# A change to a kernel

A Trainium2 kernel in Tile. Each change is traced through the code before it is run; then its result is given, and at the end why.

## The inputs

From the reference program:

~~~python
D_MODEL = 1024
BATCH = 1
SEQ = 512
DEPTH = 1
ATTN_HEADS = 8
ATTN_HEAD_DIM = 64
ATTN_WIDTH = ATTN_HEADS * ATTN_HEAD_DIM
KV_RANK = 256
IDX_HEADS = 8
IDX_DIM = 64
TOPK_MAX = 256
ATTN_QBLOCK = 64
N_BUCKETS = 32
MAX_DISTANCE = 128
SSM_HEADS = 16
SSM_HEAD_DIM = 64
SSM_INNER = SSM_HEADS * SSM_HEAD_DIM
SSM_GROUPS = 2
SSM_STATE = 128
CONV_WIDTH = 4
CONV_CH = SSM_INNER + 2 * SSM_GROUPS * SSM_STATE
SSD_CHUNK = 128
N_EXPERTS = 32
TOP_K = 4
D_EXPERT = D_MODEL
SWIGLU_LIMIT = 7.0
SWIGLU_ALPHA = 1.702
MOE_BLOCK = 128
EPS = 1e-6
SPLIT_SIZES = (ATTN_WIDTH, KV_RANK, IDX_HEADS * IDX_DIM, IDX_DIM, IDX_HEADS, SSM_INNER, CONV_CH, SSM_HEADS, 2 * D_MODEL)
D_IN = sum(SPLIT_SIZES)
kernel_name = 'hybrid_dsa_ssd_moe_adaln'
~~~

The reference program's inputs, by name, type and shape:

~~~text
x: float32 [1, 512, 1024]
c: float32 [1, 1024]
rel_bias: float32 [32, 8]
w_ada: float32 [1, 1024, 6144]
b_ada: float32 [1, 6144]
norm_mix: float32 [1, 1024]
norm_ffn: float32 [1, 1024]
w_in: float32 [1, 1024, 5976]
kv_norm: float32 [1, 256]
w_kv_up: float32 [1, 256, 1024]
q_norm: float32 [1, 64]
k_norm: float32 [1, 64]
idx_k_ln_w: float32 [1, 64]
idx_k_ln_b: float32 [1, 64]
w_attn_o: float32 [1, 512, 1024]
conv_w: float32 [1, 4, 1536]
conv_b: float32 [1, 1536]
dt_bias: float32 [1, 16]
a_log: float32 [1, 16]
d_skip: float32 [1, 16]
ssm_norm: float32 [1, 1024]
w_ssm_o: float32 [1, 1024, 1024]
w_out: float32 [1, 1024, 1024]
w_router: float32 [1, 1024, 32]
b_router: float32 [1, 32]
w_gu: float32 [1, 32, 1024, 2048]
b_gu: float32 [1, 32, 2048]
w_dn: float32 [1, 32, 1024, 1024]
b_dn: float32 [1, 32, 1024]
~~~

## The kernel

This version passes the check below. Parts that the changes do not touch are left out, as marked.

~~~python
import math
from contextlib import ExitStack
import numpy as np
import concourse.bacc as _bacc
import concourse.bass as bass
import concourse.tile as tile
from concourse import mybir
from concourse.bass_utils import run_bass_kernel_spmd
F32 = mybir.dt.float32
F32R = mybir.dt.float32r
BF = mybir.dt.bfloat16
I32 = mybir.dt.int32
U32 = mybir.dt.uint32
AF = mybir.ActivationFunctionType
OP = mybir.AluOpType
# ... lines 16 to 18 left out
P = 128
L = 512
NT = L // P
D = 1024
KD = D // P
NE = 32
FE = 1024
# ... lines 26 to 31 left out
ALPHA = 1.702
SILU7 = 7.0 * ALPHA / (1.0 + math.exp(-7.0 * ALPHA))
TBL = 640
# ... lines 35 to 46 left out
def _constants():
# ... lines 48 to 61 left out
    hot = (np.arange(32)[:, None] == bkt[None, :]).astype(np.float32)
    return cst, hot
def _layout(i):
    cst, hot = _constants()
# ... lines 66 to 79 left out
    b_gu = i["b_gu"][0]
# ... lines 81 to 107 left out
        self.tiles, self.n = tiles, n
    def __getitem__(self, i):
        return self.tiles[i[1] // self.n][i[0], i[1] % self.n, i[2]]
def program(tc, A, dbg=None, upto=99):
    nc = tc.nc
    V, S, T, G = nc.vector, nc.scalar, nc.tensor, nc.gpsimd
# ... lines 114 to 116 left out
    with ctx:
        con = ctx.enter_context(tc.tile_pool(name="con", bufs=1))
        stm = ctx.enter_context(tc.tile_pool(name="stm", bufs=1))
# ... lines 120 to 138 left out
        aux = con.tile([P, NT, NE, 6], BF, name="aux")
# ... lines 140 to 143 left out
        sel2 = con.tile([P, 2, NE], F32R, name="sel2")
# ... lines 145 to 149 left out
        def load(src, n=2048, pool=None):
            raw = (pool or stm).tile([P, 2048], F32, name="raw", tag="raw", bufs=RAW)
            nc.sync.dma_start(raw[:, 0:n], src)
            return raw
        def split(raw, n=2048, pin=False):
            hi = stm.tile([P, 2048], F32R, name="whi", tag="whi", bufs=HI)
            lo = stm.tile([P, 2048], F32R, name="wlo", tag="wlo", bufs=LO)
            S.activation(hi[:, 0:n], raw[:, 0:n], AF.Copy)
            i = V.tensor_tensor(lo[:, 0:n], raw[:, 0:n], hi[:, 0:n].bitcast(F32), op=OP.subtract)
            if pin:
                tc.keep_in_program_order(i)
            return hi, lo
        RAW, HI, LO, RAW2, HI2, R2, RAWP, EARLY = 2, 2, 2, 6, 2, 6, 1, 4
# ... lines 163 to 167 left out
        TAIL, CUT = 2, True
# ... lines 169 to 177 left out
        with ExitStack() as c1:
            W = c1.enter_context(tc.tile_pool(name="W", bufs=1))
            ps = c1.enter_context(tc.tile_pool(name="ps", bufs=2, space=PSUM))
            WB = ctx.enter_context(tc.tile_pool(name="WB", bufs=1, side="right"))
            c0 = ExitStack()
# ... lines 183 to 185 left out
            def halves():
# ... lines 187 to 249 left out
            hot = big("F1", [32, TBL])
# ... lines 251 to 322 left out
            def tok(p, xT, t, w, cols_, nk=KD, c0=0, step=None):
                hi, lo = w
                step = step or cols_
# ... lines 326 to 331 left out
            def chan(p, xT, w, c0, nk=KD, step=256):
                hi, lo = w
# ... lines 334 to 338 left out
            chunk = dict(L=A["w_in"][2], K0=A["w_kv"][0], Q0=A["w_in"][3], Q1=A["w_in"][4])
# ... lines 340 to 343 left out
            loaded, parted = [], []
# ... lines 345 to 503 left out
            def head_T(xq, which, b0):
                for b in range(2):
# ... lines 506 to 508 left out
                    S.activation((qT if which == 0 else kT)[:, b0 + b, :], p2, AF.Identity, bias=0.0,
                                 scale=qk_gain[:, which:which + 1])
# ... lines 511 to 547 left out
            def mod_load():
                ji = next(mods, None)
                if ji is not None:
                    raw = W.tile([P, 1024], F32, name="rawp", tag="rawp", bufs=RAWP)
# ... lines 552 to 636 left out
            def inner(g):
                p = pt("ss", (P, NT, P))
                for c in range(NT):
                    cs = slice(c * P, (c + 1) * P)
# ... lines 641 to 660 left out
            def ssd_sum(i):
# ... lines 662 to 664 left out
                for c in range(NT):
                    cs = slice(c * P, (c + 1) * P)
                    for h, r, lm, ca in two_:
                        T.matmul(yp[r, cs], xdt[:, c, h * 64:(h + 1) * 64], lm[:, c, :], start=True, stop=(c == 0))
                    for h, r, lm, ca in two_ if c else ():
                        T.matmul(yp[r, cs], sts[:, slot[g][c - 1], (h % 8) * 64:(h % 8 + 1) * 64],
# ... lines 671 to 673 left out
            def gate_chunk(j):
                w = weights()
                stg = r4((P, 2, L))
                for b in range(2):
# ... lines 678 to 681 left out
                    S.activation(stg[:, b, :], p, AF.Tanh, scale=0.5)
# ... lines 683 to 700 left out
            def att_logits(qt, h0):
# ... lines 702 to 704 left out
                pair = [(h, slice((h % 2) * 64, (h % 2) * 64 + 64), pt("at")) for h in (h0, h0 + 1)]
# ... lines 706 to 711 left out
            def weighed(qt, h, n, p):
# ... lines 713 to 717 left out
                S.activation(e[:, 0:n], e[:, 0:n], AF.Exp, bias=mx, accum_out=atts[qt][1][:, h:h + 1])
                atts[qt, h] = e
            def att_sum(qt, h0):
# ... lines 721 to 723 left out
                for h in (h0, h0 + 1):
# ... lines 725 to 729 left out
                    S.activation(eTs[-1][:, 0:n], p2[:, 0:n], AF.Copy)
# ... lines 731 to 734 left out
                if h0 == 6:
                    V.reciprocal(den, den)
                    V.tensor_tensor(atall[:, qt], acc.rearrange("p (h d) -> p h d", d=64),
                                    den[:, :, None].to_broadcast([P, 8, 64]), op=OP.mult)
            def att_T(qt):
# ... lines 740 to 743 left out
                hilo(aT[:, 0, :, qt * P:(qt + 1) * P], aT[:, 1, :, qt * P:(qt + 1) * P],
                     p2.rearrange("p (b q) -> p b q", q=P))
            sqs = {}
            def z_part(j, b):
# ... lines 748 to 754 left out
                S.activation(th, p, AF.Tanh, scale=0.5)
# ... lines 756 to 772 left out
            def group_scale(ct):
                g = ct // 4
                if ct % 4 == 0:
                    sqs["p"] = p = pt("sy")
                    for t in range(NT):
                        T.transpose(p[:, t * P:(t + 1) * P], sqs["r"][:, 2 * t + g:2 * t + g + 1].to_broadcast([P, P]), ident)
                yv = yD[:, ct, :]
                V.scalar_tensor_tensor(yv, yv, ssmn[:, ct:ct + 1], sqs["p"], op0=OP.mult, op1=OP.mult)
                S.activation(yhi[:, ct, :], yv, AF.Copy)
                V.tensor_tensor(ylo[:, ct, :], yv, yhi[:, ct, :].bitcast(F32), op=OP.subtract)
            atall = big("V", [P, NT, 8, 64])
            sg = big("SC", [P, 2, L])
            yhi = big("C", [P, KD, L], F32R)
# ... lines 786 to 792 left out
            aT, ylo = big("A", [P, 2, 4, L], F32R), halves()
# ... lines 794 to 797 left out
            say("aT", aT.bitcast(F32), [P, 2, 4, L])
            if upto < 2:
                return
            c0.close()
            M1 = ctx.enter_context(tc.tile_pool(name="M1", bufs=1, side="right", reuse_waits="tile"))
# ... lines 803 to 810 left out
            turn = [0, 0]
            ahead = []
            def mload():
                src = next(order, None)
                if src is None:
                    return
                i = turn[0] % (RAW2 + 2 + RAW)
                turn[0] += 1
                if i >= RAW2 + 2:
                    raw = load(src)
                else:
# ... lines 822 to 825 left out
                    raw = pool.tile([P, 2048], F32, name=name, tag=name, bufs=n)
                    nc.sync.dma_start(raw, src)
                ahead.append(raw)
            def first_split(pin):
                turn[1] += 1
                raw = ahead.pop(0)
                hi = stm.tile([P, 2048], F32R, name="whi", tag="whi", bufs=HI)
                lo = stm.tile([P, 2048], F32R, name="wlo", tag="wlo", bufs=LO)
                n = 2048 // PIECES
                for c in range(0, 2048, n):
                    cs = slice(c, c + n)
                    S.activation(hi[:, cs], raw[:, cs], AF.Copy)
                    V.tensor_tensor(lo[:, cs], raw[:, cs], hi[:, cs].bitcast(F32), op=OP.subtract)
                return hi, lo
            def biases(pool, name, n, temp, queue=nc.sync):
                b = pool.tile([P, n // 2], F32R, name=name)
                for c0 in range(0, n // 2, 512):
                    raw, tmp = temp([P, 512], F32), temp([P, 512], F32R)
                    for r in range(0, P, 32):
                        c = c0 + r // 64 * (n // 2)
                        queue.dma_start(raw[r:r + 32, :], A[name][:, c:c + 512])
                    V.tensor_scalar(raw[64:P], raw[64:P], 1.0, None, op0=OP.add)
                    S.activation(b[:, c0:c0 + 512], raw, AF.Copy)
                    S.activation(tmp, raw, AF.Copy)
                    for r in (32, 96):
                        rows_ = slice(r, r + 32)
                        V.tensor_tensor(b[rows_, c0:c0 + 512], raw[rows_], tmp[rows_].bitcast(F32), op=OP.subtract)
                return b
            bias = {}
            def shares():
                tc.keep_in_program_order(V.tensor_tensor(gates, og, mskb, op=OP.mult))
                gs = M1.tile([P, NT], F32, name="gs")
                V.tensor_reduce(gs, gates, axis=AX.X, op=OP.add)
                V.reciprocal(gs, gs)
                V.tensor_tensor(gates, gates, gs[:, :, None].to_broadcast([P, NT, NE]), op=OP.mult)
                V.tensor_copy(aux[:, :, :, 3], gates)
                V.tensor_tensor(og, gates, aux[:, :, :, 3], op=OP.subtract)
                V.tensor_copy(aux[:, :, :, 4], og)
                V.tensor_tensor(og, og, aux[:, :, :, 4], op=OP.subtract)
                V.tensor_copy(aux[:, :, :, 5], og)
                say("gates", gates, [P, NT, NE])
            def one_hot(pool, e):
                hot = pool.tile([P, NT, P], BF, name="hot", tag="hot", bufs=1 if pool is M1 else 2)
                tc.keep_in_program_order(
                    V.tensor_tensor(hot, iota[:, None, :].to_broadcast([P, NT, P]),
                                    rankm[:, :, e:e + 1].to_broadcast([P, NT, P]), op=OP.is_equal))
                return hot
            mix = _Parts([], 2)
            rest = list(range(NS, KD))
            mT = None
            for half in range(2):
                wa = weights()
                if half < RAW2 - 4:
                    mload()
                for j2 in range(2):
                    stg = r4((P, 2, L))
                    nc.sync.dma_start(stg, gd[2 * half + j2])
                    if MIX[2 * half + j2]:
                        mod_step()
                    for b in range(2):
                        p = pt("mm")
                        chan(p, (aT[:, 0], aT[:, 1]), wa, (2 * j2 + b) * P, nk=4, step=512)
                        if rest:
                            group_scale(rest.pop(0))
                        if b == 0:
                            q = 2 * half + j2
                            while rest and rest[0] < 2 * q + 2:
                                group_scale(rest.pop(0))
                            mix.tiles.append(big(f"D{q}", [P, 2, L]))
                        V.scalar_tensor_tensor(mix[:, 4 * half + 2 * j2 + b, :], stg[:, b, :], 1.0, p, op0=OP.add, op1=OP.mult)
            if BGU == 0:
                bias["b_gu"] = biases(M1, "b_gu", 2 * FE, r2)
            half_ = con.tile([P, 1], F32, name="half")
            V.memset(half_, 0.5)
            for j in range(4):
                mload()
                w = weights()
                if BGU == j + 1:
                    bias["b_gu"] = biases(M1, "b_gu", 2 * FE, r2)
                if j == 0:
                    mT = big("A", [P, KD, L], F32R), _Parts([], 2)
# ... lines 907 to 938 left out
            wr = big("K", [P, KD, NE])
# ... lines 940 to 942 left out
            bfc = con.tile([P, KD], F32, name="bfc")
# ... lines 944 to 953 left out
            def mixed_out(t, j, w):
                p = pt("mm")
                tok(p[:, 0:256], mT, t, w, 256)
                js = slice(j * 256, (j + 1) * 256)
# ... lines 958 to 962 left out
                xT = {}
# ... lines 964 to 967 left out
                def turned():
# ... lines 969 to 971 left out
                    xT[0] = r2((P, 256))
                    S.activation(xT[0], p[:, 0:256], AF.Copy)
                def routed():
                    for b in range(2):
                        k = 2 * j + b
                        T.matmul(plg[t][0:NE, 0:P], wr[:, k, :], xT[0][:, b * P:(b + 1) * P],
                                 start=(k == 0), stop=(k == KD - 1))
                    if j == 3:
                        largest(t)
                stages = [squared, turned, routed] + [lambda: second_norm(t)] * (j == 3)
                due.extend((item[0] + d, f) for d, f in zip(LATE, stages))
                item[0] += 1
            item, due = [0], []
            def turn_due(end=False):
                due.sort(key=lambda d: d[0])
                while due and (end or due[0][0] < item[0]):
                    due.pop(0)[1]()
            rxs = {}
            def second_norm(t):
# ... lines 991 to 996 left out
                V.tensor_scalar(y.bitcast(I32), s1[:, 3:4].bitcast(I32), 1, None, op0=OP.logical_shift_right)
                V.tensor_scalar(y.bitcast(I32), y.bitcast(I32), -1.0, float(0x5E3759DF - (1 << 31)), op0=OP.mult, op1=OP.add)
                for i in range(3):
                    V.scalar_tensor_tensor(d, y, s1[:, 1 + i:2 + i], y, op0=OP.mult, op1=OP.mult)
                    V.scalar_tensor_tensor(y, d, 3.0, y, op0=OP.subtract, op1=OP.mult)
                rxs[t] = y
                hx = xas.pop(t)
                i = V.scalar_tensor_tensor(hx, hx, y, bf, op0=OP.mult, op1=OP.add)
                if HPIN:
                    tc.keep_in_program_order(i)
                (nc.sync if t == NT - 1 else G).dma_start(h2d[t * P:(t + 1) * P, :], hx)
            def largest(t):
                lt = sm([NE, P], name="lt")
                S.activation(lt, plg[t][0:NE, 0:P], AF.Copy)
# ... lines 1011 to 1013 left out
                if LPIN:
                    tc.keep_in_program_order(i)
# ... lines 1016 to 1019 left out
                V.tensor_scalar(og[:, t, :], lg[:, t, :], mx8[:, t, 0:1], None, op0=OP.subtract)
# ... lines 1021 to 1026 left out
            for k in range(KD):
                T.matmul(p[0:NE, 0:1], wr[:, k, :], bfc[:, k:k + 1], start=(k == 0), stop=(k == KD - 1))
# ... lines 1029 to 1031 left out
            T.matmul(p[:, 0:NE], cc.to_broadcast([NE, P]), ident[0:NE, 0:NE], start=True, stop=True)
# ... lines 1033 to 1036 left out
            for t in range(NT):
                V.memset(aux[:, t, :, 0], float(t))
            V.memset(aux[:, :, :, 2], 1.0)
            V.tensor_copy(aux[:, :, :, 1], cst[:, 5 * P:5 * P + 1, None].to_broadcast([P, NT, NE]))
            ws = [weights(), weights()]
            for t in range(NT):
                xas[t] = r4() if t % 2 else W.tile([P, D], F32, name="rawp", tag="rawp", bufs=RAWP)
                for j in (2, 3):
                    mixed_out(t, j, ws[j - 2])
# ... lines 1046 to 1048 left out
            for _ in range(SPLITS[0]):
                parted.append(first_split(PINS))
            turn_due(True)
            for _ in range(SPLITS[1]):
                parted.append(first_split(PINS))
# ... lines 1054 to 1056 left out
            pr = pt("ss", (P, NT, NE))
            for t in range(NT):
                for u in range(t):
                    T.matmul(pr[:, t, :], oneb, mskb[:, u, :], start=(u == 0), stop=False)
                T.matmul(pr[:, t, :], trib, mskb[:, t, :], start=(t == 0), stop=True)
            pc = pt("ss")
            for t in range(NT):
                T.matmul(pc[:, 0:NE], oneb, mskb[:, t, :], start=(t == 0), stop=(t == NT - 1))
            cnt = M1.tile([P, NE], F32, name="cnt")
            V.tensor_copy(cnt, pc[:, 0:NE])
            V.scalar_tensor_tensor(rankm, pr, 1.0, mskb, op0=OP.add, op1=OP.mult)
            hot0 = one_hot(M1, 0)
            say("rankm", rankm, [P, NT, NE])
        if upto < 3:
            return
        def block_parts(M, mp, nbuf):
            def mt(shape, dt=F32, name="t", bufs=None):
                return M.tile(list(shape), dt, name=name, tag=name, bufs=bufs or nbuf)
            def picked(hots, name, bufs, c):
                n = len(hots)
                p = mp.tile([P, 512], F32, name=name, tag=name, bufs=bufs)[:, 0:3 * n].rearrange("p (e c) -> p e c", c=3)
                for i, (hot, aux_of) in enumerate(hots):
                    for t in range(NT):
                        T.matmul(p[:, i, :], hot[:, t, :], aux_of(t)[:, c:c + 3], start=(t == 0), stop=(t == NT - 1))
# ... lines 1081 to 1098 stand in the diff
            def transposed(src, name, split_=True, b=None, into=None, scale=1.0):
                if into is None:
                    hi = mt([P, KD, P], F32R if split_ else F32, name=name + "h", bufs=nbuf)
                    lo = mt([P, KD, P], F32R, name=name + "l", bufs=nbuf) if split_ else None
                else:
                    hi, lo = into
                for b in range(2) if b is None else (b,):
                    p = mp.tile([P, 4, P], F32, name="tr", tag="tr", bufs=2)
                    for k in range(4):
                        T.transpose(p[:, k, :], src[:, (4 * b + k) * P:(4 * b + k + 1) * P], ident)
                    S.activation(hi[:, 4 * b:4 * b + 4, :], p, AF.Copy, scale=scale)
                    if split_ and scale == 1.0:
                        V.tensor_tensor(lo[:, 4 * b:4 * b + 4, :], p, hi[:, 4 * b:4 * b + 4, :].bitcast(F32),
                                        op=OP.subtract)
                    elif split_:
                        V.scalar_tensor_tensor(lo[:, 4 * b:4 * b + 4, :], p, scale,
                                               hi[:, 4 * b:4 * b + 4, :].bitcast(F32), op0=OP.mult, op1=OP.subtract)
                return hi, lo
            def gated(act, p):
                S.activation(act, p, AF.Silu, scale=ALPHA)
            def upped(u, p, act):
                V.tensor_scalar(u, p, 8.0, -6.0, op0=OP.min, op1=OP.max)
                V.scalar_tensor_tensor(act, act, SILU7, u, op0=OP.min, op1=OP.mult)
# ... lines 1122 to 1128 stand in the diff
            def msplit(raw, pin=False):
                turn[1] += 1
                if turn[1] > 12 * NE - TAIL:
                    hi = stm.tile([P, 2048], F32R, name="whi", tag="whi", bufs=HI)
                    lo = stm.tile([P, 2048], F32R, name="wlo", tag="wlo", bufs=LO)
                    for c in range(0, 2048, 512):
                        cs = slice(c, c + 512)
                        S.activation(hi[:, cs], raw[:, cs], AF.Copy)
                        V.tensor_tensor(lo[:, cs], raw[:, cs], hi[:, cs].bitcast(F32), op=OP.subtract)
                    return hi, lo
                if (turn[1] - 1) % (HI + HI2) < HI:
                    return split(raw, pin=pin or turn[1] <= EARLY)
                hi = M.tile([P, 2048], F32R, name="mhi", tag="mhi", bufs=HI2)
                lo = M.tile([P, 2048], F32R, name="mlo", tag="mlo", bufs=HI2)
                S.activation(hi, raw, AF.Copy)
                i = V.tensor_tensor(lo, raw, hi.bitcast(F32), op=OP.subtract)
                if pin:
                    tc.keep_in_program_order(i)
# ... lines 1147 to 1168 stand in the diff
                    half, c = divmod(c0, b.shape[1])
                    T.matmul(p, sel2[:, half, e:e + 1].to_broadcast([P, P]), b[:, c:c + 512], start=True, stop=False)
                for i in range(2):
                    hi, lo = weights()
                    for k in range(4):
                        ws, kk = slice(k * 512, (k + 1) * 512), 4 * i + k
                        T.matmul(p, x[0][:, kk, :], hi[:, ws], start=(b is None and kk == 0), stop=False)
# ... lines 1176 to 1183 stand in the diff
                q, gi, si = slots(hots)
                for i, e in enumerate(es):
                    info[e] = gi[:, i:i + 1], si[:, i:i + 1], (hots, q, i)
            def gates_of(es):
                hots, q, _ = info[es[0]][2]
                gate = share(hots, q)
                for i, e in enumerate(es):
                    info[e] = *info[e][0:2], gate[:, i:i + 1]
            def gather(e):
                xg = mt([P, D], name="xg", bufs=2)
                G.indirect_dma_start(out=xg, out_offset=None, in_=h2d,
                                     in_offset=bass.IndirectOffsetOnAxis(ap=info[e][0], axis=0))
                return xg
            def down(e, aT, y, n):
                ns = slice(n * 512, (n + 1) * 512)
                p = three(aT, None, e, n * 512, "dn", 2)
                V.scalar_tensor_tensor(y[:, ns], p, info[e][2], gf[:, ns], op0=OP.mult, op1=OP.mult)
            spare = {}
            def sized(name):
                return spare[name].pop(0) if spare[name] else mt([P, D], name=name, bufs=2 if name == "y" else 1)
            def shared_biases():
                b = mt([P, KD, P], F32R, name="ah").rearrange("p k c -> p (k c)")
                raw = sized("y")
                for r in range(0, 96, 32):
                    G.dma_start(raw[r:r + 32, :], A["b_dn"])
                V.memset(raw[96:P, :], 0.0)
                S.activation(b, raw, AF.Copy)
                V.tensor_tensor(b[32:64, :], raw[32:64, :], b[32:64, :].bitcast(F32), op=OP.subtract)
                gg = mt([P, 2, NT, P], F32R, name="al")
                gc, gT = gg[:, 0].rearrange("p t (a e) -> p t a e", e=NE), gg[:, 1]
                V.memset(gc[:, :, 3, :].bitcast(F32), 0.0)
                for a in range(2):
                    V.tensor_copy(gc[:, :, a, :], gates)
                V.tensor_tensor(gc[:, :, 2, :], gates, gc[:, :, 0, :].bitcast(F32), op=OP.subtract)
                p = mp.tile([P, NT, P], F32, name="tr", tag="tr", bufs=2)
                for t in range(NT):
                    T.transpose(p[:, t, :], gg[:, 0, t, :].bitcast(F32), ident)
                S.activation(gT, p, AF.Copy)
                return gT, b
            def shared_down(t, gT, b):
                y = sized("y")
                for n in range(2):
                    ns = slice(n * 512, (n + 1) * 512)
                    p = mp.tile([P, 512], F32, name="dn", tag="dn", bufs=2)
                    T.matmul(p, gT[:, t, :], b[:, ns], start=True, stop=True)
                    V.tensor_tensor(y[:, ns], p, gf[:, ns], op=OP.mult)
                G.dma_start(out[t * P:(t + 1) * P, :], y, accum_op=OP.add)
            route([0])
            xg = gather(0)
            gf = mt([P, D], name="gf", bufs=1)
            spare.update(act=[mt([P, FE], name="act", bufs=1)], y=[mt([P, D], name="y", bufs=2) for _ in range(2)])
# ... lines 1235 to 1309 stand in the diff
            with tc.For_i(0, nb):
                gf = ot([P, D], name="ogf")
                nc.sync.dma_start(gf, _bcast(modd[3:4, :], D))
                ob = ot([32, 2 * FE], name="obgu")
                nc.sync.dma_start(ob, A["b_gu"])
                V.tensor_scalar(ob[:, FE:], ob[:, FE:], 1.0, None, op0=OP.add)
                le, ev, sel = ot([P, NE], name="le"), ot([P, 4], name="ev"), ot([P, NE], name="sel")
                V.tensor_scalar(le, cum, bc, None, op0=OP.is_le)
                V.tensor_reduce(ev[:, 0:1], le, axis=AX.X, op=OP.add)
                V.tensor_tensor(le, le, more, op=OP.mult)
                V.tensor_reduce(ev[:, 1:2], le, axis=AX.X, op=OP.add)
                V.tensor_tensor(ev[:, 2:3], bc, ev[:, 1:2], op=OP.subtract)
                V.tensor_scalar(ev[:, 2:3], ev[:, 2:3], 1.0, 128.0, op0=OP.add, op1=OP.mult)
                V.tensor_scalar(ev[:, 3:4], ev[:, 0:1], 1.0, None, op0=OP.add)
                V.tensor_scalar(sel, iota[:, 0:NE], ev[:, 3:4], None, op0=OP.is_equal)
                sb = sel[:, None, :].to_broadcast([P, NT, NE])
                tm = ot([P, NT, NE], name="tm")
                rk = ot([P, NT, 1], name="rk")
                gt = ot([P, NT, 1], name="gt")
                V.tensor_tensor(tm, rankm, sb, op=OP.mult)
                V.tensor_reduce(rk[:, :, 0], tm, axis=AX.X, op=OP.add)
                V.tensor_scalar(rk[:, :, 0], rk[:, :, 0], ev[:, 2:3], None, op0=OP.subtract)
                V.tensor_tensor(tm, gates, sb, op=OP.mult)
                V.tensor_reduce(gt[:, :, 0], tm, axis=AX.X, op=OP.add)
                ax = ot([P, NT, 6], BF, name="ax")
                V.tensor_copy(ax[:, :, 0:3], aux[:, :, 0, 0:3])
                for i in range(3):
                    V.tensor_copy(ax[:, :, 3 + i], gt[:, :, 0])
                    if i < 2:
                        V.tensor_tensor(gt[:, :, 0], gt[:, :, 0], ax[:, :, 3 + i], op=OP.subtract)
                hot = ot([P, NT, P], BF, name="hot")
                V.tensor_tensor(hot, iota[:, None, :].to_broadcast([P, NT, P]), rk.to_broadcast([P, NT, P]),
                                op=OP.is_equal)
                hots = [(hot, lambda t: ax[:, t, :])]
                q, gi, si = slots(hots)
                gate = share(hots, q)
                xg = ot([P, D], name="xg")
                G.indirect_dma_start(out=xg, out_offset=None, in_=h2d,
                                     in_offset=bass.IndirectOffsetOnAxis(ap=gi[:, 0:1], axis=0))
                xT, _ = transposed(xg, "x", False)
                eh = ot([32, 1], name="eh")
                V.tensor_tensor(eh, cst[0:32, 5 * P + 3:5 * P + 4], ev[0:32, 0:1], op=OP.is_equal)
                def wide(src, per, c):
                    row = O.tile([P, 1], I32, name="row", tag="row", bufs=2)
                    V.tensor_scalar(ev[:, 3:4], ev[:, 0:1], float(per * P), float(c * P), op0=OP.mult, op1=OP.add)
                    V.tensor_tensor(row, ev[:, 3:4], cst[:, 5 * P:5 * P + 1], op=OP.add)
                    raw = O.tile([P, 2048], F32, name="oraw", tag="oraw", bufs=4)
                    G.indirect_dma_start(out=raw, out_offset=None, in_=src,
                                         in_offset=bass.IndirectOffsetOnAxis(ap=row[:, :1], axis=0))
                    return raw
                def four(p, x, src, per, c, b, c0):
                    if b is not None:
                        T.matmul(p, eh.to_broadcast([32, P]), b[:, c0:c0 + 512], start=True, stop=False)
                    for i in range(2):
                        w = wide(src.rearrange("c p n -> (c p) n"), per, c + i)
                        for k in range(4):
                            kk = 4 * i + k
                            T.matmul(p, x[:, kk, :], w[:, k * 512:(k + 1) * 512], start=(b is None and kk == 0),
                                     stop=(kk == KD - 1))
                act = ot([P, FE], name="act")
                for f in range(2):
                    fs = slice(f * 512, (f + 1) * 512)
                    u = ot([P, 512], name="u")
                    pg, pu = (op.tile([P, 512], F32, name="gu", tag="gu", bufs=2) for _ in range(2))
                    four(pg, xT, A["w_gu"], 8, 4 * f, ob, f * 512)
                    gated(act[:, fs], pg)
                    four(pu, xT, A["w_gu"], 8, 4 * f + 2, ob, FE + f * 512)
                    upped(u, pu, act[:, fs])
                aT, _ = transposed(act, "a", False, scale=1.0 / ALPHA)
                y = ot([P, D], name="y")
                for n in range(2):
                    p = op.tile([P, 512], F32, name="dn", tag="dn", bufs=2)
                    four(p, aT, A["w_dn"], 4, 2 * n, None, n * 512)
                    ns = slice(n * 512, (n + 1) * 512)
                    V.scalar_tensor_tensor(y[:, ns], p, gate, gf[:, ns], op0=OP.mult, op1=OP.mult)
                put(y, si)
                V.tensor_scalar(bc, bc, 1.0, None, op0=OP.add)
_INS = [("cst", (128, 680)), ("hot", (32, 640)), ("x", (512, 1024)), ("cols", (128, 114)), ("rel", (32, 8)),
# ... lines 1388 to 1390 left out
        ("w_gu", (256, 128, 2048)), ("w_dn", (128, 128, 2048)), ("b_gu", (32, 2048)), ("b_dn", (32, 1024))]
# ... lines 1392 to 1400 left out
~~~

## The check

Each version is built for the chip and then run in the instruction-level simulator with its race detector on. The run must end, and the outputs must be finite and agree with the reference within bounds. A version can fail by a data race, a semaphore race, a deadlock, NaN or inf, wrong values, a read of memory that it has not written, or a refusal by the build. The simulator fills memory that was never written with NaN and refuses most reads of bytes that still belong to an earlier tile. Tile gives a tile its slot at its first write; tiles of one tag take their slots in the order in which the code first writes them, while other ready work may be reordered; a deadlock over slots is found when the kernel is built. The race detector takes semaphore waits and drains, with what follows from them, as order. Queue order serves between TensorE's matmuls and transposes, except in the row-tile case below; on another engine it does not order a compute instruction's write after an earlier compute instruction's read, whatever the distance. It also counts as data races, when nothing orders them, two engines on one PSUM bank and 32-partition quadrant, reads included; two matmuls from different row tiles of one tiling mode into one bank and quadrant; and two Pool instructions in which different Q7 cores both read or both write the same 16 partitions, the cores being counted from each operand's start partition. A wait on an engine's compute instruction covers its earlier compute instructions. Most reads of SBUF or PSUM bytes last written under another tensor's name are refused, padding included.

## Change 1, to the kernel above

~~~diff
--- before.py
+++ after.py
@@ -1081,18 +1081,21 @@
                 return p.rearrange("p e c -> p c e")
             def slots(hots):
                 n = len(hots)
-                q = mt([P, 8, n], name="q")
+                q = mt([P, 8, n], name="q", bufs=nbuf + 1)
                 V.tensor_copy(q[:, 0:3, :], picked(hots, "mi", 1, 0))
-                gi, si = mt([P, n], I32, name="gi"), mt([P, n], I32, name="si")
+                return rows_of(q, n)
+            def rows_of(q, n):
+                gi, si = mt([P, n], I32, name="gi", bufs=nbuf + 1), mt([P, n], I32, name="si", bufs=nbuf + 1)
                 V.scalar_tensor_tensor(q[:, 6], q[:, 0], 128.0, q[:, 1], op0=OP.mult, op1=OP.add)
                 V.tensor_copy(gi, q[:, 6])
                 V.tensor_scalar(q[:, 7], q[:, 2], cm512, c512, op0=OP.mult, op1=OP.add)
                 V.tensor_tensor(si, q[:, 6], q[:, 7], op=OP.add)
                 return q, gi, si
             def share(hots, q):
-                n = len(hots)
-                gate = mt([P, n], name="gate")
                 V.tensor_copy(q[:, 3:6, :], picked(hots, "dn", 2, 3))
+                return share_of(q, len(hots))
+            def share_of(q, n):
+                gate = mt([P, n], name="gate", bufs=nbuf + 1)
                 V.tensor_tensor(gate, q[:, 3], q[:, 4], op=OP.add)
                 V.tensor_tensor(gate, gate, q[:, 5], op=OP.add)
                 return gate
@@ -1122,7 +1125,15 @@
             def put(y, si, out=out):
                 G.indirect_dma_start(out=out, out_offset=bass.IndirectOffsetOnAxis(ap=si, axis=0), in_=y,
                                      in_offset=None, compute_op=OP.add)
-            return slots, share, transposed, gated, upped, put
+            def all_picked(p, i, hot, aux_of):
+                for t in range(NT):
+                    T.matmul(p[:, i, :], hot[:, t, :], aux_of(t), start=(t == 0), stop=(t == NT - 1))
+            def all_of(p, n):
+                q = mt([P, 8, n], name="q", bufs=nbuf + 1)
+                V.tensor_copy(q[:, 0:6, :], p.rearrange("p e c -> p c e"))
+                q, gi, si = rows_of(q, n)
+                return gi, si, share_of(q, n)
+            return slots, share, transposed, gated, upped, put, all_picked, all_of
         with ExitStack() as c2:
             M = c2.enter_context(tc.tile_pool(name="M", bufs=1, reuse_waits="tile"))
             mp = c2.enter_context(tc.tile_pool(name="mp", bufs=1, space=PSUM, reuse_waits="tile"))
@@ -1147,22 +1158,18 @@
                 return hi, lo
             def mt(shape, dt=F32, name="t", bufs=2):
                 return M.tile(list(shape), dt, name=name, tag=name, bufs=bufs)
-            held = []
             def refill(pin=False):
                 if ahead:
                     parted.append(msplit(ahead.pop(0), pin))
                 mload()
             def weights():
-                if len(held) != 1:
-                    refill()
-                if held:
-                    held.pop()
+                refill()
                 return parted.pop(0)
             more, cum = (M1.tile([P, NE], F32, name=n_) for n_ in ("more", "cum"))
             nbt = M1.tile([P, 1], I32, name="nbt")
             for _ in range(RAW):
                 mload()
-            slots, share, transposed, gated, upped, put = block_parts(M, mp, 2)
+            slots, share, transposed, gated, upped, put, all_picked, all_of = block_parts(M, mp, 2)
             def three(x, b, e, c0, tag, bufs):
                 p = mp.tile([P, 512], F32, name=tag, tag=tag, bufs=bufs)
                 if b is not None:
@@ -1176,8 +1183,8 @@
                         T.matmul(p, x[0][:, kk, :], lo[:, ws], start=False, stop=False)
                         T.matmul(p, x[1][:, kk, :], hi[:, ws], start=False, stop=(kk == KD - 1))
                 return p
-            groups = {0: [1, 2]}
-            groups.update({e: list(range(e + 2, min(e + 6, NE))) for e in range(1, NE - 2, 4)})
+            groups = {0: [1, 2, 3]}
+            groups.update({e: list(range(e + 3, min(e + 7, NE))) for e in range(1, NE - 3, 4)})
             info = {}
             def route(es):
                 hots = [(hot0 if e == 0 else one_hot(M, e), lambda t, e=e: aux[:, t, e, :]) for e in es]
@@ -1235,75 +1242,115 @@
             parted += [msplit(ahead.pop(0)) for _ in range(EARLY - sum(SPLITS))]
             tc.keep_in_program_order(G.dma_start(gf, _bcast(modd[3:4, :], D)))
             xT_next = transposed(xg, "x")
-            prev = None
-            for e in range(NE + 1):
-                if e < NE:
-                    xT = xT_next
+            xT = xT_next
+            route(groups[0])
+            xg = gather(1)
+            act = sized("act")
+            aT = None
+            for f in range(2):
+                fs = slice(f * 512, (f + 1) * 512)
+                u = mt([P, 512], name="u", bufs=1)
+                gated(act[:, fs], three(xT, bias["b_gu"], 0, f * 512, "gu", 3))
+                if f == 0:
+                    shares()
+                    gates_of([0])
+                    gates_of(groups[0])
+                upped(u, three(xT, bias["b_gu"], 0, FE + f * 512, "gu", 3), act[:, fs])
+                if f == 0:
+                    shared = shared_biases()
+                    xT_next = transposed(xg, "x")
+                    xg = gather(2)
+                else:
+                    for t in range(NT):
+                        shared_down(t, *shared)
+                aT = transposed(act, "a", b=f, into=aT, scale=1.0 / ALPHA)
+            few = mt([P, NE], name="few", bufs=1)
+            tc.keep_in_program_order(V.tensor_scalar(more, cnt, 128.5, None, op0=OP.is_gt))
+            for lim in (256.5, 384.5):
+                V.tensor_scalar(few, cnt, lim, None, op0=OP.is_gt)
+                V.tensor_tensor(more, more, few, op=OP.add)
+            V.tensor_copy(cum, more)
+            for d in (1, 2, 4, 8, 16):
+                V.tensor_copy(few, cum)
+                V.tensor_tensor(cum[:, d:], few[:, d:], few[:, 0:NE - d], op=OP.add)
+            V.tensor_copy(nbt, cum[:, NE - 1:NE])
+            def chunk(p, x, i, start):
+                hi, lo = parted.pop(0)
+                for k in range(4):
+                    ws, kk = slice(k * 512, (k + 1) * 512), 4 * i + k
+                    T.matmul(p, x[0][:, kk, :], hi[:, ws], start=(start and kk == 0), stop=False)
+                    T.matmul(p, x[0][:, kk, :], lo[:, ws], start=False, stop=False)
+                    T.matmul(p, x[1][:, kk, :], hi[:, ws], start=False, stop=(kk == KD - 1))
+            def group(x, e, c0, take):
+                if c0 is None:
+                    p = mp.tile([P, 512], F32, name="dn", tag="dn", bufs=2)
+                else:
+                    p = mp.tile([P, 512], F32, name="gu", tag="gu", bufs=3)
+                    b = bias["b_gu"]
+                    half, c = divmod(c0, b.shape[1])
+                    T.matmul(p, sel2[:, half, e:e + 1].to_broadcast([P, P]), b[:, c:c + 512], start=True, stop=False)
+                for i in range(2):
+                    chunk(p, x, i, c0 is None)
+                    if i:
+                        take(p)
+                    refill()
+            routing = []
+            def hot_step():
+                if routing:
+                    routing.pop(0)()
+            def routed(es):
+                p = mp.tile([P, 512], F32, name="mi", tag="mi", bufs=1)[:, 0:6 * len(es)].rearrange("p (e c) -> p e c", c=6)
+                hots = {}
+                def step(i):
+                    if i:
+                        all_picked(p, i - 1, hots.pop(i - 1), lambda t: aux[:, t, es[i - 1], :])
+                    if i < len(es):
+                        hots[i] = one_hot(M, es[i])
+                def end():
+                    gi, si, gate = all_of(p, len(es))
+                    for i, e in enumerate(es):
+                        info[e] = gi[:, i:i + 1], si[:, i:i + 1], gate[:, i:i + 1]
+                return [lambda i=i: step(i) for i in range(len(es) + 1)] + [end]
+            with tc.manual_schedule(engines={mybir.EngineType.PE, mybir.EngineType.DVE, mybir.EngineType.Activation}):
+                for e in range(1, NE + 1):
+                    prev, xT, aT = aT, xT_next, None
+                    if e < NE:
+                        act = sized("act")
+                        xT_next = None
+                    y = sized("y")
                     if e in groups:
-                        route(groups[e])
-                        if e:
-                            gates_of(groups[e])
-                    if e == 0:
-                        xg = gather(1)
-                    act = sized("act")
-                if prev is not None:
-                    y = sized("y")
-                if CUT and e == NE:
-                    halves_ = M.tile([P, 2], I32, name="halves")
+                        routing += routed(groups[e])
+                    if e == NE:
+                        halves_ = M.tile([P, 2], I32, name="halves")
+                        for f in range(2):
+                            V.tensor_scalar(halves_[:, f:f + 1], info[e - 1][1], 2.0, float(f), op0=OP.mult, op1=OP.add)
                     for f in range(2):
-                        V.tensor_scalar(halves_[:, f:f + 1], info[e - 1][1], 2.0, float(f), op0=OP.mult, op1=OP.add)
-                aT = None
-                for f in range(2):
-                    fs = slice(f * 512, (f + 1) * 512)
+                        fs = slice(f * 512, (f + 1) * 512)
+                        if e < NE:
+                            group(xT, e, f * 512, lambda p: gated(act[:, fs], p))
+                            hot_step()
+                            u = mt([P, 512], name="u", bufs=1)
+                            group(xT, e, FE + f * 512, lambda p: upped(u, p, act[:, fs]))
+                            if e + 1 < NE:
+                                xT_next = transposed(xg, "x", b=f, into=xT_next)
+                            hot_step()
+                        group(prev, e - 1, None, lambda p: V.scalar_tensor_tensor(
+                            y[:, fs], p, info[e - 1][2], gf[:, fs], op0=OP.mult, op1=OP.mult))
+                        if e < NE:
+                            aT = transposed(act, "a", b=f, into=aT, scale=1.0 / ALPHA)
+                            hot_step()
+                        else:
+                            put(y[:, fs], halves_[:, f:f + 1], out.rearrange("r (h c) -> (r h) c", h=2))
+                        if f and e + 2 < NE:
+                            xg = gather(e + 2)
                     if e < NE:
-                        u = mt([P, 512], name="u", bufs=1)
-                        gated(act[:, fs], three(xT, bias["b_gu"], e, f * 512, "gu", 3))
-                        if e + f == 0:
-                            shares()
-                            gates_of([0])
-                            gates_of(groups[0])
-                        last = (e, f) == (NE - 1, 1)
-                        if last:
-                            held.extend("no")
-                        upped(u, three(xT, bias["b_gu"], e, FE + f * 512, "gu", 3), act[:, fs])
-                        if last:
-                            refill(True)
-                            aT = transposed(act, "a", b=f, into=aT, scale=1.0 / ALPHA)
-                    if e + f == 0:
-                        shared = shared_biases()
-                    if (e, f) == (0, 1):
-                        for t in range(NT):
-                            shared_down(t, *shared)
-                    if prev is not None:
-                        down(e - 1, prev, y, f)
-                        if CUT and e == NE:
-                            put(y[:, fs], halves_[:, f:f + 1], out.rearrange("r (h c) -> (r h) c", h=2))
-                    if (e, f) == (1, 0):
-                        few = mt([P, NE], name="few", bufs=1)
-                        tc.keep_in_program_order(V.tensor_scalar(more, cnt, 128.5, None, op0=OP.is_gt))
-                        for lim in (256.5, 384.5):
-                            V.tensor_scalar(few, cnt, lim, None, op0=OP.is_gt)
-                            V.tensor_tensor(more, more, few, op=OP.add)
-                        V.tensor_copy(cum, more)
-                        for d in (1, 2, 4, 8, 16):
-                            V.tensor_copy(few, cum)
-                            V.tensor_tensor(cum[:, d:], few[:, d:], few[:, 0:NE - d], op=OP.add)
-                        V.tensor_copy(nbt, cum[:, NE - 1:NE])
-                    if e + 1 < NE and f == 0:
-                        xT_next = transposed(xg, "x")
-                        if e + 2 < NE:
-                            xg = gather(e + 2)
-                    if e < NE and not last:
-                        aT = transposed(act, "a", b=f, into=aT, scale=1.0 / ALPHA)
-                if prev is not None and not (CUT and e == NE):
-                    put(y, info[e - 1][1])
-                prev = aT
+                        put(y, info[e - 1][1])
         with ExitStack() as c3:
             O = c3.enter_context(tc.tile_pool(name="O", bufs=1))
             op = c3.enter_context(tc.tile_pool(name="op", bufs=1, space=PSUM))
             def ot(shape, dt=F32, name="t"):
                 return O.tile(list(shape), dt, name=name, tag=name, bufs=1)
-            slots, share, transposed, gated, upped, put = block_parts(O, op, 1)
+            slots, share, transposed, gated, upped, put, all_picked, all_of = block_parts(O, op, 1)
             bc = ot([P, 1], name="bc")
             V.memset(bc, 0.0)
             nb = nc.values_load(nbt[0:1, 0:1], min_val=0, max_val=12)
~~~

### Trace

1. The hunks in order.
   - `slots`/`share` are divided into `rows_of` and `share_of`. Tags `q`, `gi`, `si`, `gate` go from nbuf to nbuf + 1 slots.
   - `all_picked` and `all_of` are added: six columns per expert into one PSUM tile, and one copy to `q[:, 0:6, :]`.
   - `held` is dropped, so `weights()` is always `refill()` and then `parted.pop(0)`.
   - `groups` becomes {0: [1,2,3], 1: [4..7], 5: [8..11], ...}.
   - Expert 0 is unrolled ahead of the loop, and the `few`/`cum` block moves there.
   - Experts 1..32 run under `tc.manual_schedule` for PE, DVE and Activation, through `group`, `chunk` and `hot_step`. Among the tags touched are whi/wlo, mhi/mlo, gu, dn, tr, mi, hot. The special handling with `last`, `held.extend("no")` and `refill(True)` is removed.

2. Routing columns. `all_picked` writes `p[:, i, :]` with 6 columns; `aux[:, t, e, :]` has 6. For 4 experts that is 24 fp32 columns, inside one bank of tag `mi`. Each expert's four matmuls (t = 0..3) run with nothing of the same tile between them, start at t = 0. A later expert's start clears the bits of the bank, but the earlier group is complete and its data stays, as the Trainium skill's page on PSUM states. `q` is [P, 8, n]: 0:6 are copied in, then 6 and 7 are written by `rows_of`. `share_of` reads 3..5. All are written before they are read.

3. Is expert info ready for each gather? Group 0 gives 1, 2, 3 before the loop. At e=1 `routing` gets 4 steps plus a final pick plus `end`, which is 6. `hot_step` runs three times per f, six per e, so `end` runs at e=1, f=1, after the last transpose. `gather(3)` follows, and `gather(4)` comes at e=2. At e=5 experts 8..11 are routed, and `gather(8)` comes at e=6. The last group is e=25 with [28..31]. Late binding: `step(i)` binds `i=i`, and `all_picked` calls its lambda immediately. `take` is also called immediately, so `y`, `fs` and `info[e - 1]` hold the right values.

4. Activations. Before the loop `xT_next` is expert 1 and `xg` is expert 2. At e=1, `xT_next = None`, f=0 writes k 0..3 and f=1 writes k 4..7 of expert 2's tile; `gather(3)` comes after both. At e=31 no transpose of x takes place. PSUM: gu 3 + dn 2 + mi 1 + tr 2 = 8 banks, as before.

5. Weight splits, early. `EARLY` is 4, so 4 splits stand in `parted` as expert 0 starts. Expert 0 has 4 calls of `three` with 2 chunks each: split 5, chunk 1, ..., split 12, chunk 8. This part stands outside the manual schedule, so PE work of chunk 1 may go ahead while split 5 waits for its slot.
   Entering the loop: splits done 12, chunks done 8. In `group`, chunk n comes first, then `refill()` makes split n+4.

6. Middle trip. Chunk 9 is followed by split 13: (13-1) % 4 = 0 < 2, so whi. The whi sequence is 1, 2, 5, 6, 9, 10, 13, so split 13 takes the slot of split 9, whose matmuls have just been issued. Splits 15 and 16 take mhi from 11 and 12. In general split n+4 takes the slots of split n, and program order holds on PE, Activation and Vector.

7. Does the rotation hold to the end? `msplit` has `if turn[1] > 12 * NE - TAIL:`, with NE = 32 and TAIL = 2, hence for splits 383 and 384. They use `whi`/`wlo` of `stm`, where 382 % 4 = 2 and 383 % 4 = 3 would have given mhi. The two previous whi users are 381 (380 % 4 = 0) and 382 (1). So with HI = 2 slots, 383 needs the slot of 381 and 384 the slot of 382, only two splits back.

8. Where do these stand in the order? Chunks: 8 for expert 0, then 12 per trip for e = 1..31, giving 8 + 372 = 380 at the end of e=31. Chunks 381..384 are e=32's down product of expert 31. Split 383 follows chunk 379, and split 384 follows chunk 380; both are in the `group(prev, e - 1, None, ...)` call of e=31, f=1.
   The next line is `aT = transposed(act, "a", b=f, into=aT, scale=1.0 / ALPHA)` with f=1.

9. Can split 383 proceed? Its `S.activation(hi[:, cs], raw[:, cs], AF.Copy)` waits for the matmuls of chunk 381. Those read `x[0][:, 0..3]` and `x[1][:, 0..3]`, made at f=0. On PE, between 380 and 381 are only the transposes of `act` for b=1; their source was finished by `upped`, and the `tr` tiles by earlier readers. If the fixed order is per engine, chunk 381 is reachable and 383 goes through. If the fixed order were across the three engines, even 383 would be stuck, since 381 is written after it.

10. Can split 384 proceed? Its Activation copy writes the slot of split 382, and so waits for the matmuls of chunk 382. With i=1 these are kk = 4..7 of `prev`, expert 31's `aT`, b=1 half. That half of `hi` is written by `S.activation(hi[:, 4 * b:4 * b + 4, :], p, AF.Copy, scale=scale)` on Activation, behind split 384's copies in the manual order. The low half is written on Vector by `V.scalar_tensor_tensor(lo...)`, which reads that `hi` and also stands behind split 384's subtract.
    Cycle: split 384 copy → chunk 382 → activation of `aT` b=1 → (Activation order) split 384 copy.

11. Does anything break the cycle? `wlo` has LO = 2 and the same users, so no. The old code withheld refills near the end through `held` and made the last with `refill(True)`, and ran without the manual order on these engines, so the transpose copy could go ahead. Both are gone. `TAIL, CUT = 2, True` is untouched. Later overrides of `HI` or `TAIL` would be in left-out lines, and none is printed. Does the count 384 hold? `12 * NE` chunks equals 8 + 372 + 4, so `refill()` does have a source for 384 after chunk 380.

12. Remaining place: `halves_` and the two halves of `put` at e=32 read `info[31][1]`, written at e=25. `si` has 3 slots and no later group, so it is valid.

13. Weighing. Routing, transposes and PSUM use close. The tail splits, sent to whi with two slots, need chunk 382 to be done, and chunk 382 needs an Activation instruction fixed behind them. With the order held on Activation this occurs on every schedule, and slot assignment would meet it at build time. The expected outcome is a deadlock over slots; the doubt is how strictly the manual schedule holds the order.

Verdict before the run: it deadlocks (chance of passing: 8 in 100).

### Result

The version deadlocked.

~~~text
DeadlockException: Deadlock detected!
Tile whi_14574 (needed by I-14576, InstActivation from kernel.py::1147) is waiting for a slot of tag 'whi' (without tag= or offset=, a tile's tag is its name) of pool 'stm' (bufs=2); all of that tag's slots are held by whi_14534, whi_14551.
If the tiles on a line above must be live at the same time, raise bufs= for their tag or give some of them another tag.
  line 1444, in kernel: with tile.TileContext(nc) as tc:
~~~

## Trying a fix

Step 10 found it. whi_14574, needed by I-14576, is split 384's tile; whi_14534 and whi_14551, filling bufs=2 of tag whi in stm, are splits 382 and 383. The tail must instead follow the mhi rotation, whose slots chunks 379 and 380 have already released.

~~~diff
--- before.py
+++ after.py
@@ -1141,6 +1141,6 @@
                 turn[1] += 1
                 if turn[1] > 12 * NE - TAIL:
-                    hi = stm.tile([P, 2048], F32R, name="whi", tag="whi", bufs=HI)
-                    lo = stm.tile([P, 2048], F32R, name="wlo", tag="wlo", bufs=LO)
+                    hi = M.tile([P, 2048], F32R, name="mhi", tag="mhi", bufs=HI2)
+                    lo = M.tile([P, 2048], F32R, name="mlo", tag="mlo", bufs=HI2)
                     for c in range(0, 2048, 512):
                         cs = slice(c, c + 512)
~~~

Splits 383 and 384 now take the slots of 379 and 380, whose matmuls precede them in the written order, so no Activation copy waits for a chunk behind the transpose of `act`. Shapes, tags and counts of `mhi` and `mlo` already exist, so space does not grow. The piecewise copies stay. The remaining risk is a race or a second slot fault in the manual schedule that the build stopped short of showing. Chance of passing: 83 in 100.

The patched version passed the check.

The run confirms that splits 383 and 384 can use `mhi` and `mlo` under the fixed order; the patched version was not run on a chip. It cures the fault by removing the dependence on chunk 382 and adds no order. The piecewise copies and the whole change stay; only the tail's use of `stm` is given up. Writing the last `refill()` behind the `transposed(act, ...)` line is another place to mend, untested.

## Why change 1 failed

The deciding rule is slot reuse under a fixed engine order: the writer that takes a slot waits for its former reader, and that reader must need nothing held behind the writer. The slot part is in the message, the order part in the code.

The passing kernel had the same tail branch. There the code wrote the transpose of `act` at e = 31, f = 1 before the down product, and so before splits 383 and 384, with no manual order.

On a chip. The build stops while the instructions are being ordered, so no program exists and nothing reaches a chip.

The trace in hindsight. The forecast was right. Step 10 decided it, with the counts of steps 7 and 8. Step 11 holds two false statements. "withheld refills near the end through `held`": `held.extend("no")` makes two entries, and only one refill is skipped. "made the last with `refill(True)`": that call makes split 382; 383 and 384 come from the `weights()` calls of the next down product. It also missed that the old code wrote the transpose ahead of them. The first result settles step 9's doubt: the holders are 382 and 383, so 383 obtained its slot and the order is per engine. It likewise settles step 13's doubt about how strictly the order holds. Step 11 assumed that no left-out line changes `HI` or `TAIL`; the message's bufs=2 confirms `HI`.

To carry over. When a loop is put under a fixed engine order and its prefetch is moved, recount the last trips: any special case that leaves the slot rotation must find its slot's former reader depending on nothing that the fixed order holds behind the new writer.
